# Hybrid SSD and attention block with a Strassen squared-ReLU MLP

A Trainium2 kernel in Tile, and a series of changes to it. Each change is traced through the code, then its result is given.

The kernel normalises the input, runs an SSD branch and a causal attention branch, projects their outputs back onto the residual, and finishes with a squared-ReLU MLP and a final norm. Float32 operands are split into high and low float32r parts, and in the projections and the MLP three matmuls per product rebuild the precision. The MLP uses seven-product Strassen blocks: class `Up` forms each of 16 pairs in PSUM banks, `sums` stores the combined activations to `uc_d`, and `down_in`, `down_split` and `down_mm` multiply them by `w_down` in 8 chunks of 2 pairs. Tiles share slots by tag ("q" has 12, "p" 4, "ws" 2, "t" 6), and Tile orders readers and writers with semaphores. The set `kept` names the engines whose instructions must also stay in program order.

## The inputs

The reference program's inputs, by name, type and shape:

~~~text
x: float32 [1, 1024, 1024]
norm_mix_w: float32 [1, 1024]
w_in: float32 [1, 1024, 5664]
conv_w: float32 [1, 4, 1536]
conv_b: float32 [1, 1536]
dt_bias: float32 [1, 16]
a_log: float32 [1, 16]
d_skip: float32 [1, 16]
ssd_norm_w: float32 [1, 1024]
f_bias: float32 [1, 16]
w_out: float32 [1, 2048, 1024]
norm_mlp_w: float32 [1, 1024]
w_up: float32 [1, 1024, 4096]
w_down: float32 [1, 4096, 1024]
norm_final_w: float32 [1024]
~~~

## The kernel

This version passes the check below. Parts that the changes do not touch are left out, as marked.

~~~python
from collections import deque
from contextlib import ExitStack
import concourse.bass as bass
import concourse.tile as tile
from concourse import mybir
from concourse._compat import with_exitstack
from concourse.masks import make_identity
F32 = mybir.dt.float32
F32R = mybir.dt.float32r
BF16 = mybir.dt.bfloat16
AF = mybir.ActivationFunctionType
ALU = mybir.AluOpType
AX = mybir.AxisListType
P = 128
T = 1024
D = 1024
NK = D // P
NT = T // P
SSD_W = 1024
NH = 16
HD = 64
GW = 512
GH = 8
COL_Z = 0
COL_X = 1024
COL_B = 2048
COL_C = 2304
COL_DT = 2560
COL_Q = 2576
COL_K = 3600
COL_V = 4624
COL_F = 5648
FF = 4096
NF = FF // P
EPS = 1e-5
NEG = -1e30
FLOOR = -3e38
STAG = 5
VLAG = 4
# ... lines 40 to 59 left out
):
# ... lines 61 to 68 left out
    class Ordered:
        def __init__(self, engine, key):
            self.engine, self.key = engine, key
        def __getattr__(self, op):
            call = getattr(self.engine, op)
            def run(*args, **kw):
                i = call(*args, **kw)
                if self.key in kept:
                    tc.keep_in_program_order(i)
                return i
            return run
# ... lines 80 to 83 left out
    cp = ctx.enter_context(tc.tile_pool(name="cp", bufs=1))
    mp = ctx.enter_context(tc.tile_pool(name="mp", bufs=1))
    sp = ctx.enter_context(tc.tile_pool(name="sp", bufs=2))
    dp = ctx.enter_context(tc.tile_pool(name="dp", bufs=1, space=bass.MemoryType.DRAM))
    pp = ctx.enter_context(tc.tile_pool(name="pp", bufs=1, space=bass.MemoryType.PSUM))
    BUFS = {"hT": 16, "ws": 2, "w": 6, "q": 12, "v": 4, "p": 4, "p0": 4, "t": 6, "y": 2, "vt": 1}
    PBUFS = {"d": 2, "s": 3, "t": 2, "v": 1}
    def sb(tag, shape, dt, name):
        return mp.tile(shape, dt, name=name, tag=tag, bufs=BUFS[tag])
    def small(shape, tag, name, bufs=4):
        return sp.tile(shape, F32, name=name, tag=tag, bufs=bufs)
    def ps(tag, name):
        return pp.tile([P, 512], F32, name=name, tag=tag, bufs=PBUFS[tag])
    def r32(ap):
        return ap.bitcast(F32)
    xts = []
    def xload(tt):
        xt = sb("q", [P, D], F32, f"x{tt}")
        sy.dma_start(out=xt, in_=xin[tt * P:(tt + 1) * P, :])
        xts.append(xt)
# ... lines 104 to 107 left out
    ident = cp.tile([P, P], F32, name="ident")
# ... lines 109 to 116 left out
    causal = cp.tile([P, 512], BF16, name="causal")
    ve.memset(causal[:, 0:384], 0.0)
    ve.tensor_copy(causal[:, 384:512], maskf)
    warm = cp.tile([P, 1], F32, name="warm")
    ve.memset(warm, 0.0)
    ac.activation(warm, warm, AF.Exp)
    prm = cp.tile([P, 84], F32, name="prm")
# ... lines 124 to 126 left out
    def conv_wt(j, ct):
        return prm[:, j * 12 + ct:j * 12 + ct + 1]
    def conv_bs(ct):
        return prm[:, 48 + ct:49 + ct]
    def mixw(k):
        return prm[:, 76 + k:77 + k]
    def ssdw(k):
        return prm[:, 60 + k:61 + k]
    def mlpw(k):
        return prm[:, 68 + k:69 + k]
    mhalf = cp.tile([P, 1], F32, name="mhalf")
    ve.memset(mhalf, -0.5)
    def rstd_of(ss, n, name, eps=EPS):
        v = small([P, 1], "rs_v", f"v_{name}")
        gp.tensor_scalar(out=v, in0=ss, scalar1=1.0 / n, scalar2=eps, op0=ALU.mult, op1=ALU.add)
        gp.tensor_tensor(out=v, in0=v, in1=mhalf, op=ALU.pow)
        return v
    def wload(src, name):
        ws = sb("ws", [P, NK, P], F32, f"ws_{name}")
        if not isinstance(src, (list, tuple)):
            src = [(src, 0, P)]
        for s, a, b in src:
            sy.dma_start(out=ws[:, :, a:b], in_=s)
        return ws
    def wsplit(ws, name, th="w", tl="w"):
        wh = sb(th, list(ws.shape), F32R, f"wh_{name}")
        wl = sb(tl, list(ws.shape), F32R, f"wl_{name}")
        m = ws.shape[1] // 2
        for ix in ((slice(None), slice(0, m)), (slice(None), slice(m, 2 * m))):
            gp.tensor_scalar(out=wh[ix], in0=ws[ix], scalar1=1.0, scalar2=1.0, op0=ALU.mult, op1=ALU.mult)
            ve.tensor_tensor(out=wl[ix], in0=ws[ix], in1=r32(wh[ix]), op=ALU.subtract)
        return wh, wl
    def wcols(w, c0, n=P):
        return w[:, c0:c0 + n].rearrange("(k p) c -> p k c", p=P)
# ... lines 161 to 176 left out
    def xscale(tt, by):
        xt = xts[tt]
        ss = small([P, 1], "ss1", f"ss_x{tt}")
        ac.activation(junk, xt, AF.Square, accum_out=ss)
        rs = rstd_of(ss, D, f"x{tt}")
        by.tensor_scalar(out=xt, in0=xt, scalar1=rs, scalar2=1.0, op0=ALU.mult, op1=ALU.mult)
# ... lines 183 to 202 left out
    def gates():
        g3 = [P, NT, 32]
        def row(ap):
            return ap.unsqueeze(1).to_broadcast(g3)
# ... lines 207 to 228 left out
        sp_t = cp.tile([P, NT, NH], F32, name="g_sp")
# ... lines 230 to 237 left out
    yT_d = dp.tile([2 * SSD_W, T], F32, name="yT_d")
    def mm(out, lhsT, rhs, start=True, stop=True):
        te.matmul(out, lhsT, rhs, start=start, stop=stop)
    def tr(out, in_, idn):
        te.transpose(out, in_, idn)
# ... lines 243 to 248 left out
    def push(prep, body):
        queue.append([list(prep) if prep else [], body])
    def after(n, fn):
        later.append([tick[0] + n, fn])
    def run_later(until):
        due = sorted((x for x in later if x[0] <= until), key=lambda x: x[0])
        later[:] = [x for x in later if x[0] > until]
        for _, fn in due:
            fn()
    def ahead():
        for job in list(queue)[:look[0]]:
            if job[0]:
                job[0].pop(0)()
                return
# ... lines 263 to 281 left out
    def drain():
        fill(1 << 30)
    def proj_mm(wh, wl, name, done):
        for th in range(2):
            pd = ps("d", f"pj_{name}_{th}")
            n = 0
            for k in range(NK):
                for a, b in ((wh, hh), (wh, hl), (wl, hh)):
                    mm(pd, a[:, k, :], b[k][:, th * 512:(th + 1) * 512], n == 0, n == 3 * NK - 1)
                    n += 1
                    if n < 3 * NK:
                        yield
            done(th, pd)
            yield
# ... lines 296 to 298 left out
        def first():
            st["s"] = load()
# ... lines 301 to 325 left out
    def prep_cols(src, name, w):
        return split_pieces(lambda: wload(src, name), name, w)
# ... lines 328 to 331 left out
            def done(th, pd):
                ac.copy(raw[:, th * 512:(th + 1) * 512], pd)
# ... lines 334 to 338 left out
            def tap(s):
                ve.scalar_tensor_tensor(
                    out=acc[:, s:], in0=raw[:, :T - s], scalar=conv_wt(3 - s, ct), in1=acc[:, s:],
                    op0=ALU.mult, op1=ALU.add,
                )
            def last():
                o = sb("q", [P, T], F32, f"xbc_{name}")
                ac.activation(raw, acc, AF.Tanh)
                ve.scalar_tensor_tensor(out=o, in0=raw, scalar=1.0, in1=acc, op0=ALU.add, op1=ALU.mult)
                res[name[:-1] if name[0] != "x" else name[2:]] = o
# ... lines 349 to 379 left out
    def xbc_jobs(g):
        res = {}
        xbc_job(8 + g, f"b{g}", res)
        xbc_job(10 + g, f"c{g}", res)
        xbc_job(4 * g, f"x{g}0", res)
        bc_job(g, res)
        for i in range(1, 4):
            xbc_job(4 * g + i, f"x{g}{i}", res)
        return res
    gw = sb("t", [P, NK, 32], F32, "gw")
    def z_weights(g, cb, nm0, w, gate=False):
        prep = []
        nk = 3 if gate else 4
        c0 = COL_Z + g * GW + cb * 256
        for k0 in range(0, NK, nk):
            m = min(nk, NK - k0)
            nm = f"z{g}_{cb}_{nm0}_{k0}"
            rows = win[k0 * P:(k0 + m) * P]
            def load(rows=rows, nm=nm, m=m):
                ws = sb("p" if gate else "ws", [P, m, 256], F32, f"ws{nm}")
                sy.dma_start(out=ws, in_=wcols(rows, c0, 256))
                return ws
            prep += split_pieces(load, nm, w, "q" if gate and k0 else "w", gw[:, k0:k0 + m, :] if gate else None)
        return prep
    def z_job(g, cb, tts, z, w=None, gate=False):
        prep = None
        nk = 3 if gate else 4
# ... lines 407 to 435 left out
    def hb3(ap):
        return ap.unsqueeze(2).to_broadcast([P, GH, HD])
# ... lines 438 to 446 left out
            def heads(i0, i1):
                for h in range(i0, i1):
                    cs = tq["cum"][:, c, h0 + h:h0 + h + 1]
                    ac.activation(e[:, h, :], e[:, h, :], AF.Relu, scale=-1.0, bias=cs)
            def expo():
                ac.activation(e, e, AF.Exp, scale=-1.0)
            def times():
                ve.tensor_tensor(
                    out=e, in0=e, in1=cbm[:, c, :].unsqueeze(1).to_broadcast([P, GH, P]), op=ALU.mult
                )
# ... lines 457 to 478 left out
        def put(c):
            yf = py_in.pop(c)
            py = ps("v", f"py{g}_{c}")
            for i in range(4):
                tr(py[:, i * P:(i + 1) * P], yf[:, i * P:(i + 1) * P], ident)
            yt = sb("p0", [P, 4, P], F32, f"yt{g}_{c}")
            ac.copy(yt.rearrange("p i t -> p (i t)"), py)
            sy.dma_start(
                out=yT_d[g * GW:(g + 1) * GW, c * P:(c + 1) * P].rearrange("(i p) t -> p i t", p=P), in_=yt
            )
# ... lines 489 to 561 left out
                def dup(o, i):
                    gp.tensor_scalar(
                        out=o, in0=r32(i), scalar1=1.0, scalar2=1.0, op0=ALU.mult, op1=ALU.mult
                    )
                def kpart():
                    ac.copy(k1[64:128, s], pd[64:128])
                    ve.tensor_tensor(
                        out=k2[0:64, s], in0=pd[64:128], in1=r32(k1[64:128, s]), op=ALU.subtract
                    )
# ... lines 571 to 587 left out
            def done(hf, pd):
                vt = sb("vt", [P, 512], F32, f"vt{pr}_{hf}")
                ac.copy(vt, pd)
                vts.append(vt)
# ... lines 592 to 596 left out
                def split(a):
                    src = p3[:, :, a * HD:(a + 1) * HD]
                    dh = v2[a][:, hf * 4:hf * 4 + 4, 0:HD]
                    dl = v2[a][:, hf * 4:hf * 4 + 4, HD:P]
                    ac.copy(dh, src)
                    ve.tensor_tensor(out=dl, in0=src, in1=r32(dh), op=ALU.subtract)
# ... lines 603 to 615 left out
    def s_bank(h, i, b):
# ... lines 617 to 628 left out
        mm(s[:, :w], q1[:, qs], k1[:, b0:b1], True, False)
        mm(s[:, :w], q2[0:68, qs], k2[0:68, b0:b1], False, True)
        if last:
            ve.tensor_tensor_reduce(
# ... lines 633 to 638 left out
        if not last:
            return
        pt = sb("p", [P, T], F32, f"p{nm}") if i >= 4 else sb("p0", [P, 512], F32, f"p{nm}")
        if nb == 1:
            ve.tensor_scalar_mul(mx[:, 0:1], mx[:, 0:1], -1.0)
# ... lines 644 to 648 left out
        for b, (s, b0, w) in enumerate(ss):
            ac.activation(
                pt[:, b0:b0 + w], s[:, :w], AF.Exp, bias=mx[:, 0:1], accum_out=sm[:, b:b + 1]
            )
        rs = small([P, 1], "rs", f"rs{nm}")
        if nb == 1:
            ve.reciprocal(rs, sm[:, 0:1])
# ... lines 656 to 665 left out
    def tp_step(h, g, j):
        i0 = max(0, j - 4 * g)
        w0 = i0 * P
        tp = ps("t", f"tp{h}_{g}_{j}")
        for ii in range(i0, 4):
            tr(tp[:, ii * P:(ii + 1) * P], scores[h, 4 * g + ii][:, j * P:(j + 1) * P], ident)
        ph = sb("t", [P, 512], F32R, f"ph{h}_{g}_{j}")
        pl = sb("t", [P, 512], F32R, f"pl{h}_{g}_{j}")
        ac.copy(ph[:, w0:], tp[:, w0:])
        ve.tensor_tensor(out=pl[:, w0:], in0=tp[:, w0:], in1=r32(ph[:, w0:]), op=ALU.subtract)
        turned[h, g, j] = ph, pl, w0
    pos = {}
    def pv_step(h, g, j):
        nj = 4 * g + 4
        v = vs[h // 2][h % 2]
        if j == 0:
            pos[h, g] = ps("v", f"o{h}_{g}")
        po = pos[h, g]
        ph, pl, w0 = turned.pop((h, g, j))
        mm(po[:, w0:], v[:, j, :], ph[:, w0:], j == 0, False)
        mm(po[:, w0:], v[:, j, :], pl[:, w0:], False, j == nj - 1)
        if j == nj - 1:
            ob = sb("y", [64, 512], F32, f"ob{h}_{g}")
            ac.copy(ob, po[64:128])
            ve.tensor_tensor(out=ob, in0=ob, in1=po[0:64], op=ALU.add)
            sy.dma_start(
                out=yT_d[SSD_W + h * HD:SSD_W + (h + 1) * HD, g * 512:(g + 1) * 512], in_=ob
            )
    def s_cost(h, i, b):
        w = min((i + 1) * P - b * 512, 512)
        return 2 * max(w, 256)
    EG = 4
    h1 = {}
    def oproj_jobs(eg, row=None):
        w = []
        prep = []
        for e in range(EG):
            ee = eg * EG + e
            def load(ee=ee):
                ws = sb("ws", [P, D], F32, f"wso{ee}")
                sy.dma_start(out=ws, in_=wout[ee * P:(ee + 1) * P, :])
                return ws
            prep += split_pieces(load, f"o{ee}", w, "hT" if eg else ("w", "w", "q", "q")[e])
        yr = {}
        yy = {}
        def yload(th, e):
            ee = eg * EG + e
            yr[th, e] = sb("ws", [P, 512], F32, f"yr{ee}_{th}")
            sy.dma_start(out=yr[th, e], in_=yT_d[ee * P:(ee + 1) * P, th * 512:(th + 1) * 512])
        def ysplit(th, e, tag):
# ... lines 716 to 728 left out
            else:
                ac.copy(hi, src)
                ve.tensor_tensor(out=lo, in0=src, in1=r32(hi), op=ALU.subtract)
        if eg == 0:
            for e in range(2):
                prep.append(lambda e=e: yload(0, e))
            for e in range(2):
                prep.append(lambda e=e: ysplit(0, e, "v"))
                prep.append(lambda e=e: yload(0, e + 2))
        def ytag(th, e):
            if eg == 0:
                return "hT"
            if eg < EG - 1 or th == 0:
                return "vp"[th]
            return "t" if e < 3 else "y"
        def body():
            wo = [w[2 * e:2 * e + 2] for e in range(EG)]
            for th in range(2):
# ... lines 747 to 752 left out
                for ti in range(4):
                    tt = th * 4 + ti
                    if tt not in h1:
                        h1[tt] = sb("q", [P, D], F32, f"h1_{tt}")
                        sy.dma_start(out=h1[tt], in_=xin[tt * P:(tt + 1) * P, :])
                    for dh in range(2):
                        pd = ps("d" if eg in (0, EG - 1) else "ds"[dh], f"po{eg}_{tt}_{dh}")
                        n = 0
                        for e in range(EG):
                            a = ys[e]
                            wh, wl = wo[e]
                            for yi, wt in ((0, wh), (0, wl), (1, wh)):
# ... lines 765 to 769 left out
                                if n < 3 * EG:
                                    yield
                        dst = h1[tt][:, dh * 512:(dh + 1) * 512]
                        ve.tensor_tensor(out=dst, in0=dst, in1=pd, op=ALU.add)
                        if row is not None:
                            row(tt, dh)
# ... lines 776 to 778 left out
    wz = [], []
    prep = [z_weights(0, 0, 0, wz[0]), z_weights(0, 1, 0, wz[1], True)]
    for piece in prep[0][0::3]:
        piece()
# ... lines 783 to 790 left out
    dskip = cp.tile([P, NH], F32, name="dskip")
    sy.dma_start(out=dskip, in_=d_skip[0].partition_broadcast(P))
    hbias = cp.tile([P, 32], F32, name="hbias")
# ... lines 794 to 797 left out
    hsgn = cp.tile([P, 32], F32, name="hsgn")
    ve.memset(hsgn[:, 0:16], 1.0)
    ve.memset(hsgn[:, 16:32], -1.0)
    hdec = cp.tile([P, 32], F32, name="hdec")
# ... lines 802 to 807 left out
    sy.dma_start(out=praw[68:76], in_=norm_mlp_w.rearrange("o (c p) -> (o c) p", p=P))
    kept.update("tvag")
    xscale(0, ve)
    xscale(1, ve)
# ... lines 812 to 823 left out
    for pr in range(4):
# ... lines 825 to 840 left out
        fill(12)
    kept.clear()
    ptr = ps("t", "ptr")
    te.transpose(ptr[:, 0:76], praw, ident[0:76, 0:76])
    ve.tensor_scalar_mul(prm[:, 0:60], ptr[:, 0:60], 0.5)
# ... lines 846 to 860 left out
    cum_d = dp.tile([16, T], F32, name="cum_d")
    sy.dma_start(out=cum_d, in_=cum_t[0:16])
    cq_d = dp.tile([16, 4, T], F32, name="cq_d")
    ck_d = dp.tile([16, 4, T], F32, name="ck_d")
# ... lines 865 to 882 left out
    ce_d = dp.tile([16, NT], F32, name="ce_d")
# ... lines 884 to 886 left out
    cdb = cp.tile([P, NH, NT], F32, name="cdb")
# ... lines 888 to 890 left out
    )
    pt = ps("t", "tq_cum")
    for c in range(NT):
        te.transpose(pt[:, c * 32:(c + 1) * 32], cum_t[:, c * P:(c + 1) * P], ident[0:32, 0:32])
    tq = {"dt": sp_t}
    for nm in ("cum", "ecum", "dec"):
        tq[nm] = cp.tile([P, NT, NH], F32, name=f"tq_{nm}")
# ... lines 898 to 905 left out
    for job in "bcxzyB":
        if job == "z":
            z_job(1, 0, range(4), z1)
        elif job == "B":
            bc_job(1, res1)
        else:
            ct = {"b": 9, "c": 11, "x": 4, "y": 5}[job]
            xbc_job(ct, {"b": "b1", "c": "c1", "x": "x10", "y": "x11"}[job], res1)
    while "3" not in res0:
        fill(1)
    kept.add("t")
    ssd_scan(0, res0, z0, (9, 8, 7), (28,))
    xbc_job(6, "x12", res1)
# ... lines 919 to 946 left out
    def width(h, g, j):
        return 512 - P * max(0, j - 4 * g)
    own = {}
    for n, st in enumerate(steps):
        c = 2 * width(*st)
        if n + 1 < len(steps):
            c += width(*steps[n + 1])
        for u in plan.get(st, ()):
            c += s_cost(*u)
        own[st] = c
    target = sum(own[st] for st in steps if st[0] == 3) / 12 + 3072
    debt = 0.0
    tp_step(*steps[0])
    for n, st in enumerate(steps):
        h, g, j = st
        if g == 0 and j == 0:
            if h + 2 < NH:
                qk_job(h + 2)
                if h % 2 == 0:
                    v_job(h // 2 + 1)
            if h + 3 == NH:
                look[0], every[0] = 1, 2
                oproj_jobs(0)
        if n + 1 < len(steps):
            tp_step(*steps[n + 1])
        debt += max(0.0, target - own[st])
        units = plan.get(st, ())
        total = int(debt / 512)
        debt -= 512 * total
        seq = [("s", u) for u in units]
        if j == 4 * g + 3:
            seq = [("v", st)] + seq + [None]
        else:
            seq = seq + [("v", st)]
        parts = len(seq)
        for k, unit in enumerate(seq):
            fill(total * (k + 1) // parts - total * k // parts)
            if unit is not None:
                (s_bank if unit[0] == "s" else pv_step)(*unit[1])
    kept.discard("t")
    drain()
    for eg in range(1, EG - 1):
        oproj_jobs(eg)
    h1_d = dp.tile([T, D], F32, name="h1_d")
    HK = NK // 2
    gq = {m: [None] * HK for m in ("b11", "b21", "b22", "t1", "t2", "t3", "t4")}
    nts, sq_ss = {}, {}
    def gtile(m, k):
        o = sb("hT" if m in ("b11", "b21", "t1", "t2") else "q", [P, 2, 512], F32R, f"g_{m}_{k}")
        gq[m][k] = o
        return o
    def parts(o, src, low_by):
        ac.copy(o[:, 0], src)
        low_by.tensor_tensor(out=o[:, 1], in0=src, in1=r32(o[:, 0]), op=ALU.subtract)
    def norm_row(tt, dh):
        if tt < NT - 1 and dh == 0:
            return
        if tt not in nts:
            nts[tt] = sb("ws" if tt in (4, 5) else "p", [P, D], F32, f"hn{tt}")
            sq_ss[tt] = small([P, 2], "ss3", f"ss_m{tt}", 8)
        nt, ss = nts[tt], sq_ss[tt]
        if tt == NT - 1:
            sl = slice(dh * 512, (dh + 1) * 512)
            ac.activation(nt[:, sl], h1[tt][:, sl], AF.Square, accum_out=ss[:, dh:dh + 1])
            if dh == 0:
                return
            gp.tensor_tensor(out=ss[:, 0:1], in0=ss[:, 0:1], in1=ss[:, 1:2], op=ALU.add)
        else:
            ac.activation(nt, h1[tt], AF.Square, accum_out=ss[:, 0:1])
        rs = rstd_of(ss[:, 0:1], D, f"m{tt}")
        ve.tensor_scalar_mul(nt, h1[tt], rs)
        sy.dma_start(out=h1_d[tt * P:(tt + 1) * P, :], in_=h1[tt])
    def quarter(m, k, pt, w):
        o = gtile(m, k)
        ac.activation(o[:, 0, :], pt, AF.Copy, scale=w)
        ve.scalar_tensor_tensor(
            out=o[:, 1, :], in0=pt, scalar=w, in1=r32(o[:, 0, :]), op0=ALU.mult, op1=ALU.subtract
        )
    cc, ta = {}, {}
    def left(j):
        k, i = j // 2, j % 2
        kk = k + HK * i
        if i == 0:
            cc[k] = sb("q", [P, 2, 512], F32, f"cc{k}")
        pt = ps("ttv"[j % 3], f"nt_l{kk}")
        for ti in range(4):
            tr(pt[:, ti * P:(ti + 1) * P], nts[ti][:, kk * P:(kk + 1) * P], ident)
        quarter(("b11", "b21")[i], k, pt, mlpw(kk))
        ac.activation(cc[k][:, i, :], pt, AF.Copy, scale=mlpw(kk))
    p12, p22 = {}, {}
    def right_turn(k, hf):
        if k % 2 == 0:
            p12[k // 2, hf] = ps("t", f"nt_r{k}_{hf}")
        if hf == 0:
            p22[k] = ps("sssv"[k], f"nt_r{k + HK}")
        for ti in range(2):
            c0 = (k % 2) * 256 + ti * P
            tr(p12[k // 2, hf][:, c0:c0 + P], nts[4 + 2 * hf + ti][:, k * P:(k + 1) * P], ident)
        for ti in range(2):
            c0 = hf * 256 + ti * P
            kk = k + HK
            tr(p22[k][:, c0:c0 + P], nts[4 + 2 * hf + ti][:, kk * P:(kk + 1) * P], ident)
# ... lines 1049 to 1061 left out
    NPAIR = NF // 2
    U = [P, 2, HK, P]
    uraw, uop = {}, {}
    def up_load(p):
        uraw[p] = []
        for hf in range(2):
            ws = sb("v", [P, HK, 2 * P], F32, f"ws_up{p}_{hf}")
            sy.dma_start(out=ws, in_=wcols(wup[hf * 512:(hf + 1) * 512], p * 2 * P, 2 * P))
            uraw[p].append(ws)
        k1, k2 = uraw[p]
        uop[p] = {"a11": k1[:, :, 0:P], "a12": k2[:, :, 0:P], "a22": k2[:, :, P:]}
    def up_add(p, m, thrift=0):
        k1, k2 = uraw[p]
        a11, a21, a12, a22 = k1[:, :, 0:P], k1[:, :, P:], k2[:, :, 0:P], k2[:, :, P:]
        ops = uop[p]
        def add(m, x, y, op, by, into=None):
            ops[m] = sb("p0", [P, HK, P], F32, f"us_{m}_{p}") if into is None else into
            by.tensor_tensor(out=ops[m], in0=x, in1=y, op=op)
        if m == "s1" and thrift == 1:
            add("s1", a21, a22, ALU.add, gp)
        elif m == "s2":
            add("s1", a21, a22, ALU.add, gp)
            add("s2", ops["s1"], a11, ALU.subtract, gp, ops["s1"] if thrift == 1 else None)
        elif m == "s3":
            add("s3", a11, a21, ALU.subtract, gp)
        elif m == "s4":
            add("s4", a12, ops["s2"], ALU.subtract, gp if thrift else ve, ops["s2"] if thrift else None)
    def up_parts(p, m):
        o = sb("w", U, F32R, f"uo_{m}_{p}")
        parts(o, uop[p][m], ve)
        uop[p][m + "o"] = o
    def up_split(p, m, thrift=0):
        up_add(p, m, thrift)
        up_parts(p, m)
    def up_mm(bank, p, m, b, first):
        o = uop[p][m + "o"]
        n = 0
        for k in range(HK):
            g = gq[b][k]
            for x, y in ((0, 0), (0, 1), (1, 0)):
                n += 1
                te.matmul(
                    bank, o[:, x, k, :], g[:, y, :], start=first and n == 1, stop=n == 3 * HK,
                    skip_group_check=True,
                )
    uc_d = [dp.tile([P, 4, 7, P], F32, name=f"uc_d{p}") for p in range(NPAIR)]
    UM = ("a11", "s1", "s3", "s2", "a12", "s4", "a22")
    def v3(ap):
        return ap.rearrange("p (i t) -> p i t", t=P)
    class Up:
        def __init__(self, p, tags="dst", by_ve=False, homes=("p", "p", "ws")):
            self.p, self.tags, self.by_ve, self.homes = p, tags, by_ve, homes
            self.bank, self.st = {}, {}
            self.u3 = None
        def prod(self, c, m, b):
            first = c not in self.bank
            if first:
                self.bank[c] = ps(self.tags["abc".index(c)], f"pu_{c}{self.p}")
            up_mm(self.bank[c], self.p, m, b, first)
            return self.bank[c]
        def view(self, m):
            n = UM.index(m)
            j = n // 2
            if j not in self.st:
                self.st[j] = sb(self.homes[j], [P, 4, 2, P], F32, f"uc{self.p}_{j}")
            return self.st[j][:, :, n % 2, :]
        def tmp(self, nm):
            return sb("t", [P, 512], F32, f"u{nm}_{self.p}")
        def act(self, v):
            if self.by_ve:
                ve.scalar_tensor_tensor(out=v, in0=v, scalar=0.0, in1=v, op0=ALU.max, op1=ALU.mult)
            else:
                ac.activation(v, v, AF.Relu)
                ac.activation(v, v, AF.Square)
        def m1(self):
            self.prod("a", "a11", "b11")
        def r1(self):
            self.t1 = sb(("y", "y", "vt")[self.p % 3], [P, 512], F32, f"ut1_{self.p}")
            ac.copy(self.t1, self.bank["a"])
        def m2(self):
            self.prod("a", "a12", "b21")
        def r2(self):
            v = self.view("a11")
            ac.activation(v, v3(self.bank["a"]), AF.Relu)
            ac.activation(v, v, AF.Square)
        def m6(self):
            self.prod("b", "s2", "t2")
        def r6(self):
            self.u2 = self.tmp("u2")
            ve.tensor_tensor(out=self.u2, in0=self.bank["b"], in1=self.t1, op=ALU.add)
        def third(self, bank):
            if self.u3 is None:
                self.u3 = self.tmp("u3")
                ve.tensor_tensor(out=self.u3, in0=bank, in1=self.t1, op=ALU.add)
            else:
                ve.tensor_tensor(out=self.u3, in0=bank, in1=self.u3, op=ALU.add)
                self.act(self.u3)
        def m7(self):
            self.prod("b", "s3", "t3")
        def r7(self):
            self.third(self.bank["b"])
        def m5(self):
            self.prod("c", "s1", "t1")
        def r5(self):
            self.third(self.bank["c"])
        def m4(self):
            self.prod("b", "a22", "t4")
        def r4(self):
            v = self.view("a12")
            ve.tensor_tensor(out=v, in0=v3(self.bank["b"]), in1=v3(self.t1), op=ALU.add)
            self.act(v)
        def m3(self):
            self.prod("c", "s4", "b22")
        def r3(self):
            u2 = self.u2
            ve.tensor_tensor(out=u2, in0=self.bank["c"], in1=u2, op=ALU.add)
            self.act(u2)
        def sums(self, by=gp):
            a21, a22, view = v3(self.u2), v3(self.u3), self.view
            by.tensor_tensor(out=view("s3"), in0=view("a11"), in1=a21, op=ALU.subtract)
            by.tensor_tensor(out=view("s1"), in0=a21, in1=a22, op=ALU.add)
            by.tensor_tensor(out=view("s2"), in0=view("s1"), in1=view("a11"), op=ALU.subtract)
            by.tensor_tensor(out=view("s4"), in0=view("a12"), in1=view("s2"), op=ALU.subtract)
            d = uc_d[self.p]
            for j in range(3):
                sy.dma_start(out=d[:, :, 2 * j:2 * j + 2, :], in_=self.st[j])
            sy.dma_start(out=d[:, :, 6, :], in_=a22)
        def step(self, n):
            getattr(self, f"m{n}")()
            getattr(self, f"r{n}")()
            if n == 3:
                self.sums()
    OP = {1: "a11", 2: "a12", 6: "s2", 7: "s3", 5: "s1", 4: "a22", 3: "s4"}
    def row(tt, dh):
        norm_row(tt, dh)
        if dh == 1 and tt == 3:
            kept.add("g")
            for p in range(2):
                up_load(p)
            for j in range(2 * HK):
                after(22 + 6 * j, lambda j=j: left(j))
            for p in range(2):
                after(25, lambda p=p: up_add(p, "s2", 1))
                after(50, lambda p=p: up_add(p, "s3", 1))
            for n, m in enumerate(("a11", "a12", "s2")):
                for p in range(2):
                    after(34 + 18 * n + 9 * p, lambda p=p, m=m: up_parts(p, m))
            for k in (0, 2):
                after(76 + 4 * k, lambda k=k: [fn(i, 0) for fn in (right_turn, right_sums) for i in (k, k + 1)])
    oproj_jobs(EG - 1, row)
    fill(2 * (EG - 2) * NT * 3 * EG + NT * 3 * EG)
    kept.add("t")
    drain()
    kept.update("tvag")
    u0, u1 = pair = [Up(p, "dts") for p in range(2)]
    tb = {}
    def hi(m, k, src):
        ac.copy(gtile(m, k)[:, 0], src)
    def lo(m, k, src, by=ve):
        o = gq[m][k]
        by.tensor_tensor(out=o[:, 1], in0=src, in1=r32(o[:, 0]), op=ALU.subtract)
    def hi2(k):
        hi("t2", k, ta[k][:, 1, :])
    def lo2(k):
        lo("t2", k, ta[k][:, 1, :])
    def hi1(k):
        hi("t1", k, ta[k][:, 0, :])
    def lo1(k):
        lo("t1", k, ta[k][:, 0, :])
    def sum3(k):
        tb[k] = sb("t", [P, 512], F32, f"tb{k}")
        ve.scalar_tensor_tensor(
            out=tb[k], in0=p22[k], scalar=mlpw(k + HK), in1=cc[k][:, 0, :], op0=ALU.mult, op1=ALU.subtract
        )
        hi("t3", k, tb[k])
    def lo3(k):
        lo("t3", k, tb[k])
    def sum4(k):
        gp.tensor_tensor(out=cc[k][:, 1, :], in0=cc[k][:, 1, :], in1=ta[k][:, 1, :], op=ALU.subtract)
    def hi22(k):
        ac.activation(gtile("b22", k)[:, 0, :], p22[k], AF.Copy, scale=mlpw(k + HK))
    def lo22(k):
        o = gq["b22"][k]
        ve.scalar_tensor_tensor(
            out=o[:, 1, :], in0=p22[k], scalar=mlpw(k + HK), in1=r32(o[:, 0, :]),
            op0=ALU.mult, op1=ALU.subtract,
        )
    u0.m1()
    u0.r1()
    u1.m1()
    up_parts(0, "s3")
    u1.r1()
    up_parts(1, "s3")
    for k in range(HK):
        right_turn(k, 1)
    u0.m2()
    u1.m2()
    right_sums(0, 1)
    hi2(0)
    for k in range(1, HK):
        right_sums(k, 1)
        hi2(k)
        lo2(k - 1)
    u0.r2()
    sum3(0)
    lo2(3)
    u0.m6()
    u1.m6()
    sum3(1)
    lo3(0)
# ... lines 1272 to 1274 left out
    lo3(1)
    u0.r6()
    u1.r2()
    sum3(3)
    lo3(2)
    lo3(3)
    u0.m7()
    hi1(0)
    hi1(1)
    u1.r6()
    u1.m7()
    for p in range(2):
        up_add(p, "s1", 1)
    lo1(0)
    hi22(0)
    lo1(1)
    hi22(1)
    lo22(0)
    lo22(1)
    hi1(2)
    up_parts(0, "s1")
    hi1(3)
    lo1(2)
    lo1(3)
    up_parts(1, "s1")
    u0.m5()
    u1.m5()
    up_parts(0, "a22")
    up_parts(1, "a22")
    for p in range(2):
        up_add(p, "s4", 1)
    u0.r7()
    u1.r7()
    for k in range(HK):
        hi("t4", k, cc[k][:, 1, :])
        lo("t4", k, cc[k][:, 1, :], gp)
    u0.r5()
    u0.m4()
    u1.r5()
    hi22(2)
    lo22(2)
    hi22(3)
    lo22(3)
    up_parts(0, "s4")
    u0.r4()
    u1.m4()
    u0.m3()
    up_parts(1, "s4")
    u1.r4()
    u1.m3()
    kept.clear()
    kept.update("tg")
    u0.r3()
    u0.sums(ve)
    u1.r3()
    for p in range(2, NPAIR - 2):
        up_load(p)
        u = Up(p)
        for n in (1, 6, 2, 7, 5, 4, 3):
            up_split(p, OP[n])
            u.step(n)
            if p == 2 and n == 7:
                u1.sums()
        kept.clear()
    tails = [Up(NPAIR - 2, homes=("p", "p", "p")), Up(NPAIR - 1, by_ve=True, homes=("ws", "p", "ws"))]
    for u in tails:
        up_load(u.p)
    for n in (1, 2, 6, 5, 7, 4, 3):
        for u in tails:
            if n == 2:
                up_add(u.p, "s2", 2)
            if OP[n][0] == "a" or n == 5:
                up_parts(u.p, OP[n])
            elif n == 6:
                up_parts(u.p, "s2")
                up_add(u.p, "s4", 2)
            elif n == 7:
                up_split(u.p, "s3", 2)
            else:
                up_parts(u.p, "s4")
        for u in tails:
            getattr(u, f"m{n}")()
            getattr(u, f"r{n}")()
    CP = 2
    NCH = NPAIR // CP
    draw, dop, us_in = {}, {}, {}
    acc = {}
    wring = ["hT"] * 14 + ["w"] * 6 + ["p"] * 2
    uring = ["q"] * 10 + ["p"] * 2 + (["q"] * 8 + ["p"] * 2) * (NCH * 2)
    nd, nu = [0], [0]
    def down_load(p):
        draw[p] = []
        for f in range(2):
            ws = sb("v", [P, D], F32, f"wsd{p}_{f}")
            sy.dma_start(out=ws, in_=wdown[(2 * p + f) * P:(2 * p + f + 1) * P, :])
            draw[p].append(ws)
    def down_split(p):
        f1, f2 = draw[p]
        b11, b12, b21, b22 = f1[:, 0:512], f1[:, 512:], f2[:, 0:512], f2[:, 512:]
        src = {"b11": b11, "b21": b21, "b22": b22}
        def add(m, x, y, op):
            src[m] = sb("t", [P, 512], F32, f"ds_{m}_{p}")
            gp.tensor_tensor(out=src[m], in0=x, in1=y, op=op)
        def out(m):
            o = sb(wring[nd[0] % len(wring)], [P, 2, 512], F32R, f"do_{m}_{p}")
            nd[0] += 1
            if p == 0:
                parts(o, src[m], ve)
            else:
                hb = ps("s", f"hb_{m}_{p}")
                ac.copy(hb.bitcast(F32R), src[m])
                ac.copy(o[:, 0], src[m])
                ve.tensor_tensor(out=o[:, 1], in0=src[m], in1=hb, op=ALU.subtract)
            dop[p, m] = o
        out("b11")
        add("t1", b12, b11, ALU.subtract)
        out("t1")
        add("t3", b22, b12, ALU.subtract)
        out("t3")
        add("t2", b22, src["t1"], ALU.subtract)
        out("t2")
        out("b21")
        out("b22")
        add("t4", b21, src["t2"], ALU.subtract)
        out("t4")
    def down_in(c, i, which=(0, 1)):
        for a, b in [((0, 4), (4, 7))[w] for w in which]:
            for p in range(c * CP, (c + 1) * CP):
                o = sb(uring[nu[0] % len(uring)], [P, 2, b - a, P], F32R, f"ui{p}_{i}_{a}")
                nu[0] += 1
                sy.dma_start(out=r32(o[:, 1]), in_=uc_d[p][:, i, a:b])
                ac.copy(o[:, 0], r32(o[:, 1]))
                gp.tensor_tensor(out=o[:, 1], in0=r32(o[:, 1]), in1=r32(o[:, 0]), op=ALU.subtract)
                us_in[p, i, a // 4] = o
    def down_mm(c, i):
        last = c == NCH - 1
        def prod(bank, m, b, first):
            j = UM.index(m)
            n, total = 0, 3 * CP
            for p in range(c * CP, (c + 1) * CP):
                w = dop[p, b]
                u = us_in[p, i, j // 4]
                for x, y in ((0, 0), (0, 1), (1, 0)):
                    n += 1
                    te.matmul(
                        bank, u[:, x, j % 4, :], w[:, y, :], start=first and n == 1,
                        stop=n == total, skip_group_check=True,
                    )
        def read(bank, dst):
            ve.tensor_tensor(out=dst, in0=dst, in1=bank, op=ALU.add)
        h11, h12 = h1[i][:, 0:512], h1[i][:, 512:]
        h21, h22 = h1[i + 4][:, 0:512], h1[i + 4][:, 512:]
        nm = f"{c}_{i}"
        ba = ps("d", f"pn_a{nm}")
        prod(ba, "a11", "b11", True)
        read(ba, h11)
        bb = ps("t" if c or i else "v", f"pn_b{nm}")
        prod(bb, "s1", "t1", True)
        read(bb, h22)
        bc = ps("d", f"pn_c{nm}")
        prod(bc, "s3", "t3", True)
        read(bc, h22)
        prod(ba, "s2", "t2", False)
        if c == 0:
            acc[i] = sb("p0", [P, 512], F32, f"acc{i}")
            ac.copy(acc[i], ba)
        elif not last:
            read(ba, acc[i])
        if c == NCH - 2:
            for dst in (h22, h12, h21):
                gp.tensor_tensor(out=dst, in0=dst, in1=acc[i], op=ALU.add)
        if last:
            for dst in (h22, h12, h21):
                read(ba, dst)
        bd = ps("v" if c or i else "t", f"pn_d{nm}")
        prod(bd, "a12", "b21", True)
        read(bd, h11)
        prod(bb, "s4", "b22", False)
        read(bb, h12)
        if last:
            final(i)
        prod(bc, "a22", "t4", False)
        read(bc, h21)
        if last:
            final(i + 4)
    def final(tt):
        sq = sb("hT", [P, D], F32, f"fsq{tt}")
        ss = small([P, 2], "ss2", f"ss_f{tt}")
        for hf in (1, 0) if tt >= 4 else (0, 1):
            sl = slice(hf * 512, (hf + 1) * 512)
            ac.activation(sq[:, sl], h1[tt][:, sl], AF.Square, accum_out=ss[:, hf:hf + 1])
        gp.tensor_tensor(out=ss[:, 0:1], in0=ss[:, 0:1], in1=ss[:, 1:2], op=ALU.add)
        rs = rstd_of(ss[:, 0:1], D, f"f{tt}")
        for hf in range(2):
            sl = slice(hf * 512, (hf + 1) * 512)
            if hf == 0 or tt == NT - 1:
                ve.scalar_tensor_tensor(
                    out=sq[:, sl], in0=h1[tt][:, sl], scalar=rs, in1=wfb[:, sl], op0=ALU.mult, op1=ALU.mult
                )
            else:
                ac.activation(sq[:, sl], h1[tt][:, sl], AF.Copy, scale=rs)
                gp.tensor_tensor(out=sq[:, sl], in0=sq[:, sl], in1=wfb[:, sl], op=ALU.mult)
            (sy, ac)[hf if tt == NT - 1 else 0].dma_start(out=yout[tt * P:(tt + 1) * P, sl], in_=sq[:, sl])
    kept.add("s")
    for p in range(CP):
        down_load(p)
        down_split(p)
    h1 = {}
    def back(i):
        for tt in (i, i + 4):
            h1[tt] = sb(("hT", "q", "q", "ws")[i], [P, D], F32, f"h1b_{tt}")
            sy.dma_start(out=h1[tt], in_=h1_d[tt * P:(tt + 1) * P, :])
    for i in range(4):
        if i < 2:
            down_in(0, i)
        if i < 3:
            back(i)
    wfb = None
    slots = [(c, i) for c in range(NCH) for i in range(4)]
    for n, (c, i) in enumerate(slots):
        if c + 1 < NCH and i % 2 == 0:
            down_load((c + 1) * CP + i // 2)
        if wfb is None and c == NCH - 1:
            wfb = sb("v", [P, D], F32, "wfb")
            sy.dma_start(out=wfb, in_=norm_final_w.partition_broadcast(P))
        down_mm(c, i)
        for w in range(2):
            if n + 2 < len(slots):
                down_in(*slots[n + 2], (w,))
            if n < 2 and w == 0:
                tails[n].sums((gp, ve)[n])
                if n == 1:
                    back(3)
        if n == 4:
            kept.discard("s")
        if c + 1 < NCH and i % 2 == 1:
            down_split((c + 1) * CP + i // 2)
_INS = [
    "x", "norm_mix_w", "w_in", "conv_w", "conv_b", "dt_bias", "a_log", "d_skip", "ssd_norm_w",
    "f_bias", "w_out", "norm_mlp_w", "w_up", "w_down", "norm_final_w",
]
_OUTS = [((1, 1024, 1024), "float32")]
def kernel(**inputs):
    import numpy as _np
    import concourse.bacc as _bacc
    import concourse.tile as _tile
    from concourse import mybir as _mybir
    from concourse.bass_utils import run_bass_kernel_spmd as _run
    nc = _bacc.Bacc("TRN2", target_bir_lowering=False, num_devices=1)
    arrays, args = {}, []
    for name in _INS:
        a = _np.ascontiguousarray(inputs[name])
        arrays[f"in_{name}_dram"] = a
        args.append(
            nc.dram_tensor(f"in_{name}_dram", a.shape, _mybir.dt.from_np(a.dtype), kind="ExternalInput").ap()
        )
    for i, (shape, dtype) in enumerate(_OUTS):
        dt = _mybir.dt.from_np(_np.dtype(dtype))
        args.append(nc.dram_tensor(f"out_{i}_dram", shape, dt, kind="ExternalOutput").ap())
    with _tile.TileContext(nc) as tc:
        tile_hymba_block(tc, *args)
    r = _run(nc, [arrays], core_ids=[0])
    got = tuple(r.results[0][f"out_{i}_dram"] for i in range(len(_OUTS)))
    return got[0]
~~~

## The check

Each version is built for the chip and then run in the instruction-level simulator with its race detector on. The run must end, and the outputs must be finite and agree with the reference within bounds. A version can fail by a data race (a PSUM bank conflict among them), a semaphore race, a deadlock, NaN or inf, wrong values, a read of memory that it has not written, or a refusal by the build. The simulator fills memory that was never written with NaN and refuses most reads of bytes that still belong to an earlier tile. Tile gives a tile its slot at its first write; tiles of one tag take their slots in the order in which the code first writes them, while other ready work may be reordered; a deadlock over slots is found when the kernel is built.

## Change 1, to the kernel above

~~~diff
--- before.py
+++ after.py
@@ -1109,8 +1109,8 @@
     def v3(ap):
         return ap.rearrange("p (i t) -> p i t", t=P)
     class Up:
-        def __init__(self, p, tags="dst", by_ve=False, homes=("p", "p", "ws")):
-            self.p, self.tags, self.by_ve, self.homes = p, tags, by_ve, homes
+        def __init__(self, p, tags="dst", by_ve=False):
+            self.p, self.tags, self.by_ve = p, tags, by_ve
             self.bank, self.st = {}, {}
             self.u3 = None
         def prod(self, c, m, b):
@@ -1123,7 +1123,7 @@
             n = UM.index(m)
             j = n // 2
             if j not in self.st:
-                self.st[j] = sb(self.homes[j], [P, 4, 2, P], F32, f"uc{self.p}_{j}")
+                self.st[j] = sb(("p", "p", "ws")[(3 * self.p + j) % 3], [P, 4, 2, P], F32, f"uc{self.p}_{j}")
             return self.st[j][:, :, n % 2, :]
         def tmp(self, nm):
             return sb("t", [P, 512], F32, f"u{nm}_{self.p}")
@@ -1199,7 +1199,7 @@
             for p in range(2):
                 up_load(p)
             for j in range(2 * HK):
-                after(22 + 6 * j, lambda j=j: left(j))
+                after(24 + 5 * j, lambda j=j: left(j))
             for p in range(2):
                 after(25, lambda p=p: up_add(p, "s2", 1))
                 after(50, lambda p=p: up_add(p, "s3", 1))
@@ -1299,33 +1299,32 @@
     up_parts(1, "s1")
     u0.m5()
     u1.m5()
-    up_parts(0, "a22")
-    up_parts(1, "a22")
-    for p in range(2):
-        up_add(p, "s4", 1)
-    u0.r7()
-    u1.r7()
     for k in range(HK):
         hi("t4", k, cc[k][:, 1, :])
         lo("t4", k, cc[k][:, 1, :], gp)
+    u0.r7()
+    u1.r7()
+    up_parts(0, "a22")
     u0.r5()
-    u0.m4()
+    up_parts(1, "a22")
     u1.r5()
+    for p in range(2):
+        up_add(p, "s4", 1)
     hi22(2)
     lo22(2)
     hi22(3)
     lo22(3)
+    u0.m4()
+    u1.m4()
     up_parts(0, "s4")
     u0.r4()
-    u1.m4()
-    u0.m3()
     up_parts(1, "s4")
     u1.r4()
+    u0.m3()
     u1.m3()
     kept.clear()
     kept.update("tg")
     u0.r3()
-    u0.sums(ve)
     u1.r3()
     for p in range(2, NPAIR - 2):
         up_load(p)
@@ -1333,25 +1332,12 @@
         for n in (1, 6, 2, 7, 5, 4, 3):
             up_split(p, OP[n])
             u.step(n)
-            if p == 2 and n == 7:
-                u1.sums()
-        kept.clear()
-    tails = [Up(NPAIR - 2, homes=("p", "p", "p")), Up(NPAIR - 1, by_ve=True, homes=("ws", "p", "ws"))]
+    tails = [Up(p) for p in (NPAIR - 2, NPAIR - 1)]
     for u in tails:
         up_load(u.p)
     for n in (1, 2, 6, 5, 7, 4, 3):
         for u in tails:
-            if n == 2:
-                up_add(u.p, "s2", 2)
-            if OP[n][0] == "a" or n == 5:
-                up_parts(u.p, OP[n])
-            elif n == 6:
-                up_parts(u.p, "s2")
-                up_add(u.p, "s4", 2)
-            elif n == 7:
-                up_split(u.p, "s3", 2)
-            else:
-                up_parts(u.p, "s4")
+            up_split(u.p, OP[n], True)
         for u in tails:
             getattr(u, f"m{n}")()
             getattr(u, f"r{n}")()
@@ -1359,8 +1345,8 @@
     NCH = NPAIR // CP
     draw, dop, us_in = {}, {}, {}
     acc = {}
-    wring = ["hT"] * 14 + ["w"] * 6 + ["p"] * 2
-    uring = ["q"] * 10 + ["p"] * 2 + (["q"] * 8 + ["p"] * 2) * (NCH * 2)
+    wring = ["hT"] * 14 + ["w"] * 6 + ["ws"] * 2
+    uring = ["q"] * 8 + ["p"] * 2
     nd, nu = [0], [0]
     def down_load(p):
         draw[p] = []
@@ -1381,7 +1367,7 @@
             if p == 0:
                 parts(o, src[m], ve)
             else:
-                hb = ps("s", f"hb_{m}_{p}")
+                hb = ps("v" if p < CP else "s", f"hb_{m}_{p}")
                 ac.copy(hb.bitcast(F32R), src[m])
                 ac.copy(o[:, 0], src[m])
                 ve.tensor_tensor(out=o[:, 1], in0=src[m], in1=hb, op=ALU.subtract)
@@ -1397,8 +1383,8 @@
         out("b22")
         add("t4", b21, src["t2"], ALU.subtract)
         out("t4")
-    def down_in(c, i, which=(0, 1)):
-        for a, b in [((0, 4), (4, 7))[w] for w in which]:
+    def down_in(c, i):
+        for a, b in ((0, 4), (4, 7)):
             for p in range(c * CP, (c + 1) * CP):
                 o = sb(uring[nu[0] % len(uring)], [P, 2, b - a, P], F32R, f"ui{p}_{i}_{a}")
                 nu[0] += 1
@@ -1428,7 +1414,7 @@
         ba = ps("d", f"pn_a{nm}")
         prod(ba, "a11", "b11", True)
         read(ba, h11)
-        bb = ps("t" if c or i else "v", f"pn_b{nm}")
+        bb = ps("t" if c or i else "s", f"pn_b{nm}")
         prod(bb, "s1", "t1", True)
         read(bb, h22)
         bc = ps("d", f"pn_c{nm}")
@@ -1446,7 +1432,7 @@
         if last:
             for dst in (h22, h12, h21):
                 read(ba, dst)
-        bd = ps("v" if c or i else "t", f"pn_d{nm}")
+        bd = ps("v", f"pn_d{nm}")
         prod(bd, "a12", "b21", True)
         read(bd, h11)
         prod(bb, "s4", "b22", False)
@@ -1475,20 +1461,19 @@
                 ac.activation(sq[:, sl], h1[tt][:, sl], AF.Copy, scale=rs)
                 gp.tensor_tensor(out=sq[:, sl], in0=sq[:, sl], in1=wfb[:, sl], op=ALU.mult)
             (sy, ac)[hf if tt == NT - 1 else 0].dma_start(out=yout[tt * P:(tt + 1) * P, sl], in_=sq[:, sl])
-    kept.add("s")
     for p in range(CP):
         down_load(p)
         down_split(p)
     h1 = {}
-    def back(i):
-        for tt in (i, i + 4):
-            h1[tt] = sb(("hT", "q", "q", "ws")[i], [P, D], F32, f"h1b_{tt}")
-            sy.dma_start(out=h1[tt], in_=h1_d[tt * P:(tt + 1) * P, :])
     for i in range(4):
         if i < 2:
             down_in(0, i)
-        if i < 3:
-            back(i)
+        if i == 2:
+            for u in tails:
+                u.sums(ve)
+        for tt in (i, i + 4):
+            h1[tt] = sb(("hT", "q", "q", "p")[i], [P, D], F32, f"h1b_{tt}")
+            sy.dma_start(out=h1[tt], in_=h1_d[tt * P:(tt + 1) * P, :])
     wfb = None
     slots = [(c, i) for c in range(NCH) for i in range(4)]
     for n, (c, i) in enumerate(slots):
@@ -1498,15 +1483,8 @@
             wfb = sb("v", [P, D], F32, "wfb")
             sy.dma_start(out=wfb, in_=norm_final_w.partition_broadcast(P))
         down_mm(c, i)
-        for w in range(2):
-            if n + 2 < len(slots):
-                down_in(*slots[n + 2], (w,))
-            if n < 2 and w == 0:
-                tails[n].sums((gp, ve)[n])
-                if n == 1:
-                    back(3)
-        if n == 4:
-            kept.discard("s")
+        if n + 2 < len(slots):
+            down_in(*slots[n + 2])
         if c + 1 < NCH and i % 2 == 1:
             down_split((c + 1) * CP + i // 2)
 _INS = [
~~~

The change reworks the homes and rings of the up and down phases, removes the `sums` calls of `u0` and `u1`, and moves those of `tails` ahead of the `down_mm` loop. Two things are to be checked: whether every `uc_d` buffer that `down_in` reads is written first, and whether the "p" slots held by the `tails` staging tiles come free before the `h1b` loads need them.

`Up.sums` stores to `uc_d` through `d = uc_d[self.p]`. `step` calls it at `n == 3` for pairs 2 to 13, and `u.sums(ve)` at `i == 2` covers pairs 14 and 15. Pairs 0 and 1 are driven by hand, from `u0.m1()` to `u1.r3()`. `sums` needs `u2`, complete only after `r3`, and everything from there on is printed. The diff deletes `u0.sums(ve)` and `u1.sums()`, so neither pair's result reaches `uc_d`.

The first `down_in(0, 0)` takes `p = 0`, `a, b = 0, 4` and loads `uc_d[p][:, i, a:b]`, a [128, 4, 128] block with no writer at all. Tile has no dependency to wait for. The simulator finds NaN in the block being read; a chip would multiply whatever bytes that DRAM held, so the fault is real there too.

The second place holds. `(3 * self.p + j) % 3` equals `j`, so each tail has one "p" tile from `r2` and adds one in `sums`, 4 of 4. Their stores are printed before `h1b_3` and free them. The load of `uc_d[0]` reads memory never written.

Verdict: it produces NaN or inf.

Result: the version produced NaN or inf.

~~~text
NonfiniteError: uc_d0_9447 has 65536 nan elements, 100%
~~~

## Change 2, to the kernel above

~~~diff
--- before.py
+++ after.py
@@ -1336,7 +1336,8 @@
             if p == 2 and n == 7:
                 u1.sums()
         kept.clear()
-    tails = [Up(NPAIR - 2, homes=("p", "p", "p")), Up(NPAIR - 1, by_ve=True, homes=("ws", "p", "ws"))]
+    kept.add("s")
+    tails = [Up(NPAIR - 2, homes=("p", "q", "p")), Up(NPAIR - 1, by_ve=True, homes=("ws", "q", "ws"))]
     for u in tails:
         up_load(u.p)
     for n in (1, 2, 6, 5, 7, 4, 3):
@@ -1359,8 +1360,8 @@
     NCH = NPAIR // CP
     draw, dop, us_in = {}, {}, {}
     acc = {}
-    wring = ["hT"] * 14 + ["w"] * 6 + ["p"] * 2
-    uring = ["q"] * 10 + ["p"] * 2 + (["q"] * 8 + ["p"] * 2) * (NCH * 2)
+    wring = ["hT"] * 14 + ["w"] * 6 + ["ws"] * 2
+    uring = ["q"] * 8 + ["p"] * 2
     nd, nu = [0], [0]
     def down_load(p):
         draw[p] = []
@@ -1381,7 +1382,7 @@
             if p == 0:
                 parts(o, src[m], ve)
             else:
-                hb = ps("s", f"hb_{m}_{p}")
+                hb = ps("v" if p < CP else "s", f"hb_{m}_{p}")
                 ac.copy(hb.bitcast(F32R), src[m])
                 ac.copy(o[:, 0], src[m])
                 ve.tensor_tensor(out=o[:, 1], in0=src[m], in1=hb, op=ALU.subtract)
@@ -1397,8 +1398,8 @@
         out("b22")
         add("t4", b21, src["t2"], ALU.subtract)
         out("t4")
-    def down_in(c, i, which=(0, 1)):
-        for a, b in [((0, 4), (4, 7))[w] for w in which]:
+    def down_in(c, i):
+        for a, b in ((0, 4), (4, 7)):
             for p in range(c * CP, (c + 1) * CP):
                 o = sb(uring[nu[0] % len(uring)], [P, 2, b - a, P], F32R, f"ui{p}_{i}_{a}")
                 nu[0] += 1
@@ -1428,7 +1429,7 @@
         ba = ps("d", f"pn_a{nm}")
         prod(ba, "a11", "b11", True)
         read(ba, h11)
-        bb = ps("t" if c or i else "v", f"pn_b{nm}")
+        bb = ps("t" if c or i else "s", f"pn_b{nm}")
         prod(bb, "s1", "t1", True)
         read(bb, h22)
         bc = ps("d", f"pn_c{nm}")
@@ -1446,7 +1447,7 @@
         if last:
             for dst in (h22, h12, h21):
                 read(ba, dst)
-        bd = ps("v" if c or i else "t", f"pn_d{nm}")
+        bd = ps("v", f"pn_d{nm}")
         prod(bd, "a12", "b21", True)
         read(bd, h11)
         prod(bb, "s4", "b22", False)
@@ -1475,20 +1476,16 @@
                 ac.activation(sq[:, sl], h1[tt][:, sl], AF.Copy, scale=rs)
                 gp.tensor_tensor(out=sq[:, sl], in0=sq[:, sl], in1=wfb[:, sl], op=ALU.mult)
             (sy, ac)[hf if tt == NT - 1 else 0].dma_start(out=yout[tt * P:(tt + 1) * P, sl], in_=sq[:, sl])
-    kept.add("s")
     for p in range(CP):
         down_load(p)
         down_split(p)
     h1 = {}
-    def back(i):
-        for tt in (i, i + 4):
-            h1[tt] = sb(("hT", "q", "q", "ws")[i], [P, D], F32, f"h1b_{tt}")
-            sy.dma_start(out=h1[tt], in_=h1_d[tt * P:(tt + 1) * P, :])
     for i in range(4):
         if i < 2:
             down_in(0, i)
-        if i < 3:
-            back(i)
+        for tt in (i, i + 4):
+            h1[tt] = sb(("hT", "q", "q", "p")[i], [P, D], F32, f"h1b_{tt}")
+            sy.dma_start(out=h1[tt], in_=h1_d[tt * P:(tt + 1) * P, :])
     wfb = None
     slots = [(c, i) for c in range(NCH) for i in range(4)]
     for n, (c, i) in enumerate(slots):
@@ -1498,13 +1495,10 @@
             wfb = sb("v", [P, D], F32, "wfb")
             sy.dma_start(out=wfb, in_=norm_final_w.partition_broadcast(P))
         down_mm(c, i)
-        for w in range(2):
-            if n + 2 < len(slots):
-                down_in(*slots[n + 2], (w,))
-            if n < 2 and w == 0:
-                tails[n].sums((gp, ve)[n])
-                if n == 1:
-                    back(3)
+        if n < 2:
+            tails[n].sums(ve)
+        if n + 2 < len(slots):
+            down_in(*slots[n + 2])
         if n == 4:
             kept.discard("s")
         if c + 1 < NCH and i % 2 == 1:
~~~

The change moves one staging tile of each of the `tails` to "q", shortens `uring`, shifts `wring` from "p" to "ws", and loads all `h1b` tiles before the `down_mm` loop. Two things are to be checked: whether "q" can serve `tails`, `down_in` and `h1b` without a circular wait, and whether `tails[1].sums` frees its "ws" slots before `wring` needs them.

"q" has 12 slots, and the tails' matmuls release the `gtile` tiles in it. `down_in(0, 0)` and `down_in(0, 1)` take 8, and four `h1b` tiles take the rest. `down_mm(0, 0)` reads `uc_d[0]` and `uc_d[1]`, never a tail, and frees 4. Then `tails[0].sums(ve)` takes 1, and the next `down_in` takes "p", "p", "q", "q", leaving one "q" spare. `down_mm(0, 1)` frees 4 more, which with the spare covers the 5 for `tails[1]` and slot 3.

"p" is full with `h1b_3`, `h1b_7` and two tiles of `tails[0]`. The stores of `tails[0].sums(ve)` free two, and in kept sync order they precede the `down_in` loads wanting them. Every wait points backward.

`tails[1]` holds both "ws" slots from `r2` and `r4`. Each `down_split` uses 7 of the 22 `wring` entries, so pairs 0 and 1 use 0 to 13 and pair 2 uses 14 to 20. Entry 20 is the first "ws". `down_split` of pair 2 is printed after `tails[n].sums(ve)` at `n == 1`, whose stores free both slots.

Verdict: it passes the check.

Result: the version passed the check.

## Change 3, on top of change 2

~~~diff
--- before.py
+++ after.py
@@ -1379,13 +1379,10 @@
         def out(m):
             o = sb(wring[nd[0] % len(wring)], [P, 2, 512], F32R, f"do_{m}_{p}")
             nd[0] += 1
-            if p == 0:
-                parts(o, src[m], ve)
-            else:
-                hb = ps("v" if p < CP else "s", f"hb_{m}_{p}")
-                ac.copy(hb.bitcast(F32R), src[m])
-                ac.copy(o[:, 0], src[m])
-                ve.tensor_tensor(out=o[:, 1], in0=src[m], in1=hb, op=ALU.subtract)
+            hb = ps("v" if p < CP else "s", f"hb_{m}_{p}")
+            ac.copy(hb.bitcast(F32R), src[m])
+            ac.copy(o[:, 0], src[m])
+            ve.tensor_tensor(out=o[:, 1], in0=src[m], in1=hb, op=ALU.subtract)
             dop[p, m] = o
         out("b11")
         add("t1", b12, b11, ALU.subtract)
@@ -1483,6 +1480,9 @@
     for i in range(4):
         if i < 2:
             down_in(0, i)
+        if i == 2:
+            for u in tails:
+                u.sums()
         for tt in (i, i + 4):
             h1[tt] = sb(("hT", "q", "q", "p")[i], [P, D], F32, f"h1b_{tt}")
             sy.dma_start(out=h1[tt], in_=h1_d[tt * P:(tt + 1) * P, :])
@@ -1495,12 +1495,8 @@
             wfb = sb("v", [P, D], F32, "wfb")
             sy.dma_start(out=wfb, in_=norm_final_w.partition_broadcast(P))
         down_mm(c, i)
-        if n < 2:
-            tails[n].sums(ve)
         if n + 2 < len(slots):
             down_in(*slots[n + 2])
-        if n == 4:
-            kept.discard("s")
         if c + 1 < NCH and i % 2 == 1:
             down_split((c + 1) * CP + i // 2)
 _INS = [
~~~

The change sends every `down_split` product through an `hb` PSUM tile, runs the `sums` of `tails` on GpSimd before the `down_mm` loop, and leaves "s" in `kept` to the end. Two things are to be checked: whether the single "v" bank serves each `hb` tile and then `bd` without conflict, and whether no program-ordered `sy` DMA waits for a slot that only a later `sy` DMA can free.

`down_split` for pairs 0 and 1 makes 7 `hb` tiles each, 14 in the one "v" bank. Each is written by `ac.copy(hb.bitcast(F32R), src[m])` and released by one Vector subtract. `bd` of `down_mm(0, 0)` is the fifteenth and waits for the last subtract, which needs `src[m]` and `o`, no down matmul. `hb` and `o[:, 0]` hold the same rounding of `src[m]`, so the low part matches what `parts` gave. `sums` on GpSimd touches only SBUF tiles, as the Trainium skill's PSUM page requires.

At `i == 2` "q" holds 8 `ui` tiles, `h1b_1` and `h1b_5`; the tails' `st[1]` make 12. `h1b_2` and `h1b_6` then need slots freed by the tails' stores, which stand ahead of them on sync. The stores of `tails[0]` likewise free two "p" before slot 2 wants them.

Inside the loop, `down_in` at `n` reuses entries 10 back: tiles of slots `n - 1` and `n`, freed by a `down_mm` printed just before and loaded earlier. A `yout` store waits for `final`, whose inputs come from such a `down_mm` and from the `wfb` load ahead of it on sync. No wait points forward.

Verdict: it passes the check.

Result: the version passed the check.
